# A change to a kernel

A Trainium2 kernel in Tile. Each change is traced through the code before it is run; then its result is given, and at the end why.

## The inputs

From the reference program:

~~~python
D_MODEL = 1024
BATCH = 1
SEQ = 256
DEPTH = 2
GRID_W = 64
CTX_LEN = 256
MLA_HEADS = 8
Q_LORA = 256
KV_LORA = 128
NOPE_DIM = 64
ROPE_DIM = 32
V_DIM = 64
ROPE_THETA = 10000.0
Q_BLOCK = 128
SSD_HEADS = 8
SSD_HEAD_DIM = 64
SSD_INNER = SSD_HEADS * SSD_HEAD_DIM
SSD_GROUPS = 2
SSD_STATE = 64
CONV_W = 5
CHUNK = 128
MLA_COLS = Q_LORA + KV_LORA + ROPE_DIM
XBC_DIM = SSD_INNER + 2 * SSD_GROUPS * SSD_STATE
SSD_COLS = SSD_INNER + XBC_DIM + 2 * SSD_HEADS
IN_COLS = MLA_COLS + SSD_COLS
MIX_WIDTH = MLA_HEADS * V_DIM + SSD_INNER
N_GROUPS = 4
EXPERTS_PER_GROUP = 8
N_EXPERTS = N_GROUPS * EXPERTS_PER_GROUP
TOP_K_INNER = 2
EXPERT_FF = 256
EPS = 1e-6
kernel_name = "hybrid_mla_ssd_hmoe_prefix_dit"
~~~

The reference program's inputs, by name, type and shape:

~~~text
x: float32 [1, 256, 1024]
c: float32 [1, 1024]
ctx: float32 [1, 256, 1024]
c_ctx: float32 [1024]
w_mod: float32 [2, 1024, 6144]
b_mod: float32 [2, 6144]
norm1_g: float32 [2, 1024]
norm2_g: float32 [2, 1024]
w_in: float32 [2, 1024, 1712]
q_norm_g: float32 [2, 256]
w_qb: float32 [2, 256, 768]
kv_norm_g: float32 [2, 128]
w_kvb: float32 [2, 128, 1024]
conv_w: float32 [2, 5, 768]
conv_b: float32 [2, 768]
a_log: float32 [2, 2, 8]
dt_bias: float32 [2, 2, 8]
d_skip: float32 [2, 8]
ssd_norm_g: float32 [2, 512]
w_out: float32 [2, 1024, 1024]
router_w1: float32 [2, 1024, 4]
router_b1: float32 [2, 4]
router_w2: float32 [2, 1024, 32]
router_b2: float32 [2, 32]
w_gate: float32 [2, 32, 1024, 256]
w_up: float32 [2, 32, 1024, 256]
w_down: float32 [2, 32, 256, 1024]
final_g: float32 [1024]
~~~

## The kernel

This version passes the check below. Parts that the changes do not touch are left out, as marked.

~~~python
import concourse.bass as bass
import concourse.tile as tile
from concourse import mybir
F32 = mybir.dt.float32
F32R = mybir.dt.float32r
I32 = mybir.dt.int32
AF = mybir.ActivationFunctionType
ALU = mybir.AluOpType
AX = mybir.AxisListType
PSUM = bass.MemoryType.PSUM
DRAM = bass.MemoryType.DRAM
D = 1024
EPS = 1e-6
ATT_SCALE = 96.0 ** -0.5
NE = 32
CAPS = (64, 32)
RING = 1
WHB = 4
BIG_BUFS = 10
LOOK = 3
BIG = 1.0e30
LOAD_TAGS = ("RBBBBBBBBWWWWBB", "RBBBBBBWWWWBBBB")
RAW = ("RRRBRRR", "RBBRRRR")
H2M = "AVAV"
H2A = "GGGGVVVV"
LTG = ("GV", "GV")
WG = ("GV", "GV")
MG = ("GV", "GV")
XKEY = ("gu", 0, 0)
AHEAD = ((1, "B", 1, 0), (3, "B", 0, 1), (3, "B", 1, 1))
SMALL = ({2: 'ccxx', 3: 'pppq', 4: 'yyqj', 8: 'mmMM'}, {4: 'pppq', 7: 'yyqj', 6: 'ccxx', 10: 'saom', 12: 'MMlh', 16: 'kwtt'})
EARLY = 5
QUARTER = {"c": ("cv", 2), "x": ("xw", 2), "p": ("p", 3), "t": ("pT", 2), "y": ("yt", 2), "j": ("jk", 1), "q": ("xp", 2),
           "b": ("bm", 2), "m": ("sml", 2), "M": ("M", 4), "h": ("hx", 1)}
MTAGS = ("pppt", "tyyx")
MSMALL = 5
MBULK = (1, 0, 1, 0, 1, 0, 1, 0, 1, 0, 0, 0, 0, 0)
WOB = ("WWWW", "WWWW")
FB = (11, 5)
BMK = 6
LATE = ((15, 16, 17), ())
PINM = (False, True)
AH = (3, 2)
LK = (0, 1, 3, 6)
WK = 5
MAN = ((11, 16), (99, 99))
GB = 0
OE = "VVVVGGGG"
PIN0 = True
HB = "GV"
TK = (-1, -1, -1, -1, 0, 1, 2, 3)
EADD = ("GGGGGGGG", "GGGG")
SPOS = (13, 12)
EST = ((1, 1, 1), (1, 1, 1))
ET = mybir.EngineType
TAIL_ENG = {ET.PE, ET.DVE, ET.Activation, ET.Pool}
FIN_ENG = {ET.PE, ET.DVE, ET.Activation, ET.Pool}
ME = {ET.PE}
MODS = (((0, 1), (0, 2), (1, 0)), ((1, 1), (1, 2)))
ATT_W = (70.0, 45.0)
SSD_W = (28.0, 15.0)
MOD_W = (28.0, 18.0)
CPK = {}
# ... lines 64 to 67 left out
CPK_W = _o
KC = {}
# ... lines 70 to 74 left out
KC_W = _o
KC_A = KC["kcos"][0]
RPK_W = 152
def _tile_kernel(tc, A, out, dbg=None):
    nc = tc.nc
    pin = tc.keep_in_program_order
    V, S, G, T = nc.vector, nc.scalar, nc.gpsimd, nc.tensor
    from contextlib import ExitStack, nullcontext
    es = ExitStack()
    cp = es.enter_context(tc.tile_pool(name="const", bufs=1))
    P = es.enter_context(tc.tile_pool(name="main", bufs=1))
    psB = es.enter_context(tc.tile_pool(name="psB", bufs=2, space=PSUM))
    psC = es.enter_context(tc.tile_pool(name="psC", bufs=2, space=PSUM))
    psY = es.enter_context(tc.tile_pool(name="psY", bufs=1, space=PSUM))
    psT = es.enter_context(tc.tile_pool(name="psT", bufs=2, space=PSUM))
    psM = es.enter_context(tc.tile_pool(name="psM", bufs=1, space=PSUM))
    dp = es.enter_context(tc.tile_pool(name="dram", bufs=1, space=DRAM))
    def bk():
        return psB.tile([128, 512], F32, tag="bk", name="bk")
    def sc():
        return psC.tile([128, 512], F32, tag="sc", name="sc")
    def py_():
        return psY.tile([128, 512], F32, tag="py", name="py")
    def tp():
        return psT.tile([128, 512], F32, tag="tp", name="tp")
    def md_():
        return psM.tile([128, 512], F32, tag="md", name="md")
    def big(name, dt=F32):
        return P.tile([128, 2048], dt, tag="big", name=name, bufs=BIG_BUFS)
    def wh(name, dt=F32):
        return P.tile([128, 2048], dt, tag="wh", name=name, bufs=WHB)
    def ringt():
        return P.tile([128, 2048], F32, tag="ring", name="ring", bufs=RING)
    def tw(tag, bufs, name, dt=F32):
        return P.tile([128, 512], dt, tag=tag, name=name, bufs=bufs)
    def t4(name):
        return P.tile([128, D], F32, tag="t4", name=name, bufs=2)
    def sm(shape, tag, bufs=1, dt=F32):
        return P.tile(shape, dt, tag=tag, name=tag, bufs=bufs)
    pinned = [False]
    def rload(src, shape, t=None, after=None):
        n = 1
        for s in shape[1:]:
            n *= s
        v = (wh("wl") if t is None else t)[:, :n]
        if after is not None:
            V.tensor_copy(v[:, 0:1], after)
        d = nc.sync.dma_start(v, src)
        if pinned[0]:
            pin(d)
        if len(shape) == 3:
            v = v.rearrange("p (a b) -> p a b", a=shape[1])
        return v
    def dump(name, ap):
        if dbg is not None and name in dbg:
            nc.gpsimd.dma_start(dbg[name], ap)
    xs = cp.tile([128, 4, D], F32, name="xs")
    kc = cp.tile([128, KC_A + 256], F32, name="kc")
    kd = cp.tile([128, KC_W - KC_A + CPK_W + RPK_W + 128], F32, name="kd")
# ... lines 134 to 137 left out
    ke = cp.tile([128, 544], F32, name="ke")
    rw, ones, rM = ke[:, 0:288].rearrange("p (k e) -> p k e", k=8), ke[:, 288:416], ke[:, 416:544].rearrange("p (t e) -> p t e", t=4)
    cc = cp.tile([128, 8, 2], F32, name="cc")
    csT = kc[:, KC_A:KC_A + 256].rearrange("p (k m) -> p k m", k=8)
    mhalf = cp.tile([128, 8], F32, name="mhalf")
    rev = cp.tile([128, 32], F32, name="rev")
    revb = cp.tile([128, 4], F32, name="revb")
# ... lines 145 to 154 left out
    def kcs(n):
        o, w = KC[n]
        return kd[:, o - KC_A:o - KC_A + w] if o >= KC_A else kc[:, o:o + w]
    def cps(n, l):
        o, w = CPK[n]
        return cpk[:, o + l * (w // 2):o + (l + 1) * (w // 2)]
# ... lines 161 to 167 left out
    def late_consts(after):
        V.tensor_copy(kc[:, 130:131], after)
        V.tensor_copy(rpk[:, 0, 0:1], after)
        rws[0] = rw
        V.tensor_copy(kd[:, 0:1], after)
        V.tensor_copy(rws[0][:, 0, 0:1], after)
        nc.sync.dma_start(kc[:, 130:KC_A], A["kc"][:, 130:KC_A])
        nc.sync.dma_start(kd[:, 0:kd_c], A["kc"][:, KC_A:])
        nc.sync.dma_start(rpk.rearrange("p l c -> p (l c)"), A["rpk"].to_broadcast([128, 152]))
        nc.sync.dma_start(rws[0], A["rw"][0])
    def rstd_of(ss, n, dim, r=None):
        if r is None:
            r = P.tile([128, 8], F32, tag="rstd", name="rstd", bufs=4)[:, :n]
        G.tensor_scalar(r, ss, 1.0 / dim, EPS, op0=ALU.mult, op1=ALU.add)
        G.tensor_tensor(r, r, mhalf[:, :n], op=ALU.pow)
        return r
    modd = {}
    modT = {}
    def mod_norm1(l, pre=()):
        a1 = cp.tile([128, 2, 8], F32, tag="a1", name="a1", bufs=2)
        b1 = cp.tile([128, 2, 8], F32, tag="b1", name="b1", bufs=2)
        modT[l, "a1"], modT[l, "b1"] = a1, b1
        for b in range(8):
            w = pre[b] if b < len(pre) else rload(A["wm0"][l, b], [128, 8, 256], big("wm") if pre else None)
            pm = md_()
            for k in range(8):
                g = k % 4
                T.matmul(pm[32 * g:32 * g + 32, 0:256], csT[:, k, :], w[:, k], start=(k < 4), stop=(k >= 4))
            mr = tw("bm", 2, "mr")[:, 0:256]
            V.tensor_copy(mr, pm[:, 0:256])
            yield 0.9
            pt = tp()
            for s in range(2):
                T.matmul(pt[:, 2 * s:2 * s + 2], mr[:, s * 128:(s + 1) * 128], kcs("sel"), start=True, stop=True)
            V.tensor_scalar(b1[:, :, b], pt[:, 0:2], cps("bsh", l)[:, b:b + 1], None, op0=ALU.add)
            V.tensor_scalar(a1[:, :, b], pt[:, 2:4], cps("bsc", l)[:, b:b + 1], 1.0, op0=ALU.add, op1=ALU.add)
            V.tensor_scalar(a1[:, :, b], a1[:, :, b], cps("n1g", l)[:, b:b + 1], None, op0=ALU.mult)
            yield 0.1
    def qload(src, tags, after=None):
        q = []
        for n, a in enumerate(tags):
# ... lines 209 to 221 left out
            else:
                tag, bufs = QUARTER[a]
                t = P.tile([128, 520], F32, tag=tag, name="we", bufs=bufs)[:, 0:512] if a == "q" else tw(tag, bufs, "we")
            if after is not None:
                G.tensor_copy(t[:, 0:1], after)
            nc.sync.dma_start(t, src[:, n * 512:(n + 1) * 512])
            q.append(t)
        return q
    nmod = [0]
    ahead = {}
    def load_ahead(l, point):
        for p, tag, e, h in AHEAD if l else ():
            if p == point:
                v = rload(A["wgu"][1, e, h], [128, 4, 512], {"R": ringt, "B": lambda: big("we"), "W": lambda: wh("we")}[tag]())
                ahead["gu", e, h] = [v[:, n] for n in range(4)]
    def mod_group(l, i, pre=()):
        if i == 0:
            yield from mod_norm1(l)
            return
        pm = md_()
        q = {}
        def chunk(k, ahead=False):
            if k not in q and k < 8:
                src = A["wmod"][l, i - 1, k]
                if k < len(pre):
                    q[k] = [pre[k][:, g * 512:(g + 1) * 512] for g in range(4)]
                elif l and nmod[0] < MSMALL:
                    q[k] = qload(src, MTAGS[k % 2])
                    nmod[0] += 1
                elif not ahead:
                    w = rload(src, [128, 2048])
                    q[k] = [w[:, g * 512:(g + 1) * 512] for g in range(4)]
            return q.get(k)
        for k in range(8):
            if k == BMK:
                bm = tw("bm", 2, "bm")
                pin(G.memset(bm, 0.0))
                for who in range(2):
                    pin(nc.scalar.dma_start(bm[who:who + 97:32, :], A["bmod"][l, i]))
                if i == 2:
                    n2 = tw("bm", 2, "n2")
                    pin(G.memset(n2, 0.0))
                    for who in range(2):
                        pin(nc.scalar.dma_start(n2[who:who + 33:32, :], A["n2r"][l]))
            w = chunk(k)
            chunk(k + 1, True)
            for g in range(4):
                T.matmul(pm[32 * g:32 * g + 32, :], csT[:, k, :], w[g],
                         start=(k == 0), stop=(k == 7))
            yield 0.94
        mr = bm
        V.tensor_tensor(mr, pm, bm, op=ALU.add)
        if i == 2:
            V.scalar_tensor_tensor(mr[0:64], mr[0:64], 1.0, n2[0:64], op0=ALU.add, op1=ALU.mult)
        dt_ = dp.tile([128, 512], F32, tag=f"modd{l}{i}", name=f"modd{l}{i}")
        nc.gpsimd.dma_start(dt_[:], mr)
        modd[l, i] = dt_
        yield 0.01
        pt = tp()
# ... lines 281 to 284 left out
        d = cp.tile([128, 2, 8], F32, tag=nm, name=nm)
# ... lines 286 to 289 left out
    def mod_bcast(l, name, who, dst):
        i, sec = {"g1": (1, 0), "sh2": (1, 1), "a2": (2, 0), "g2": (2, 1)}[name]
        a = 64 * sec + who
        nc.gpsimd.dma_start(dst.rearrange("p (a b) -> p a b", a=2),
                            modd[l, i][a:a + 33:32, :].unsqueeze(0).to_broadcast([128, 2, 512]))
        return dst
    h2d = {}
    fin = {}
    def weave(*streams):
        live = [[g, 0.0, w] for g, w in streams]
        while live:
            cur = min(live, key=lambda e: e[1] / e[2])
            try:
                cur[1] += next(cur[0])
            except StopIteration:
                live.remove(cur)
    def drain(g):
        for _ in g:
            pass
    def take(g, n):
        for _ in range(n):
            next(g, None)
    def chain(*gens):
        for g in gens:
            yield from g
    def heads(ap):
        return ap.rearrange("p (h d) -> p h d", h=8)
    def hb(ap8):
        return ap8.unsqueeze(2).to_broadcast([128, 8, 64])
    def mixer(l):
# ... lines 320 to 324 left out
        early = [rload(A["wmod"][l, MODS[l][0][1] - 1, k], [128, 2048], big("wm")) for k in range(EARLY * l)]
        mods = chain(*[mod_group(*m, early if i == 0 else ()) for i, m in enumerate(MODS[l])])
        hT, hH, hL, xn = [], [], [], []
        wsrc = [A["wt"][l, 0], A["wt"][l, 1], A["wxbc"][l, 2], A["wxbc"][l, 0], A["wxbc"][l, 1], A["wz"][l, 0], A["wz"][l, 1]]
        wlen = [1728, 1728] + [2048] * 5
        wraw, wspl = [], []
        def loads(n, after=None):
            while len(wraw) < min(n, 7):
                i = len(wraw)
                wraw.append(rload(wsrc[i], [128, wlen[i]], big("wr") if RAW[l][i] == "B" else ringt(), after))
        def split(hi, lo, src, eng=V):
            S.activation(hi, src, AF.Copy)
            eng.tensor_tensor(lo, src, hi.bitcast(F32), op=ALU.subtract)
        def split_next(engs=(V, V)):
            n = len(wspl)
            w = wlen[n] // 2
            h_, l_ = wh("wh", F32R), wh("wl", F32R)
            for c in range(2):
                p = slice(c * w, (c + 1) * w)
                split(h_[:, p], l_[:, p], wraw[n][:, p], engs[c])
            wspl.append((h_[:, 0:2 * w], l_[:, 0:2 * w]))
        def weights(i):
            loads(i + 2)
            while len(wspl) < min(i + 2 - (i == 0), 7):
                split_next()
                loads(len(wspl) + 1)
            return wspl[i]
        def mm3(o, a, b, start, stop):
            T.matmul(o, a[0], b[0], start=start, stop=False)
            T.matmul(o, a[0], b[1], start=False, stop=False)
            T.matmul(o, a[1], b[0], start=False, stop=stop)
# ... lines 356 to 377 left out
        def lows():
            hLt = [big("hL", F32R).rearrange("p (k t) -> p k t", k=4) for _ in range(2)]
            hL.extend(hLt[k // 4][:, k % 4] for k in range(8))
        def transp(k, keep=None):
            pt = tp() if keep is None else keep
            for t in range(4):
                T.transpose(pt[:, t * 128:(t + 1) * 128], xn[t][:, k * 128:(k + 1) * 128], ident)
            if keep is not None:
                return pt
            if l == 0:
                S.activation(hT[k], pt, AF.Copy)
            else:
                modulate(k, pt)
        def modulate(k, src):
            a1, b1 = modT[l, "a1"], modT[l, "b1"]
            h = hT[k] if l == 0 else tw("M", 4, "hf")
            S.activation(h[:, 0:256], src[:, 0:256], AF.Identity, bias=b1[:, 1, k:k + 1], scale=a1[:, 1, k:k + 1])
            V.tensor_scalar(h[:, 256:512], src[:, 256:512], a1[:, 0, k:k + 1], b1[:, 0, k:k + 1],
                            op0=ALU.mult, op1=ALU.add)
            dump(f"hT{l}_{k}", h)
            split(hH[k], hL[k], h)
# ... lines 399 to 407 left out
            def more(n):
                while len(pre) < min(n, 8):
                    pre.append(rload(A["wm0"][0, len(pre)], [128, 8, 256], big("wm")))
# ... lines 411 to 430 left out
            def turn(k, t):
                if t == 0:
                    pk[k] = tp()
                T.transpose(pk[k][:, t * 128:(t + 1) * 128], xn[t][:, k * 128:(k + 1) * 128], ident)
            def scale(t, eng, h=None):
                c = slice(0, D) if h is None else slice(h * 512, (h + 1) * 512)
                if eng is V:
                    V.tensor_scalar(xn[t][:, c], xs[:, t, c], rx[:, t], None, op0=ALU.mult)
                else:
                    S.activation(xn[t][:, c], xs[:, t, c], AF.Copy, scale=rx[:, t])
# ... lines 441 to 491 left out
        def hs_(k, sl):
            return hH[k][:, sl], hL[k][:, sl]
# ... lines 494 to 512 left out
        def g_xbc(order):
            w = None
            for blk in order:
# ... lines 516 to 524 left out
                xp = P.tile([128, 520], F32, tag="xp", name="xp", bufs=2).rearrange("p (a t) -> p a t", a=2)
# ... lines 526 to 555 left out
        def g_z():
            z_ = big("zt") if ctx_out else kvqa[:, 1024:2048]
            zts.append(z_.rearrange("p (t c) -> p t c", t=len(qtiles)))
            for s in range(2):
                w = [w.rearrange("p (k c) -> p k c", k=8) for w in weights(5 + s)]
                for t in qtiles:
                    pm = bk()
                    for k in range(8):
                        mm3(pm[:, 0:256], hs_(k, slice(t * 128, (t + 1) * 128)), [v[:, k] for v in w], k == 0, k == 7)
                    S.activation(zts[0][:, t - qtiles[0], s * 256:(s + 1) * 256], pm[:, 0:256], AF.Silu)
                    yield 2.6
# ... lines 567 to 609 left out
        def cut(src, o, n, pat=None, **kw):
            v = src[:, o:o + n]
            return v if pat is None else v.rearrange(pat, **kw)
# ... lines 613 to 653 left out
        def g_k():
            kTt = big("kT").rearrange("p (i e t) -> p i e t", i=2, e=2)
            kTs.extend(kTt[:, i] for i in range(2))
            vts.append(big("vt").rearrange("p (t c) -> p t c", t=4))
            for i in range(2):
                S.activation(kTs[i][64:128, 0, :], krT[64:128], AF.Copy)
                V.tensor_copy(kTs[i][0:64, 1, :], krT[0:64])
            yield 0.0
        def g_v():
            for t in range(4):
                pm = bk()
                T.matmul(pm, kvaT[:, t * 128:(t + 1) * 128], wkv[:, 512:1024], start=True, stop=True)
                S.activation(vts[0][:, t], pm, AF.Copy)
                yield 0.86
        oTs = []
        def otile(i, t):
            p = t // 2 if l == 0 else 0
            while len(oTs) <= p:
                oTs.append(big("oT"))
            return oTs[p].rearrange("p (k t) -> p k t", k=8)[:, 4 * i:4 * i + 4, (t % 2) * 128:(t % 2 + 1) * 128]
# ... lines 674 to 689 left out
        def scores(kq, t, e):
            kT, qT = kq
            nk = 256 if t < 2 else 512
            pm = sc()
            T.matmul(pm[:, 0:nk], qT[:, e, t * 128:(t + 1) * 128], kT[:, e, 0:nk], start=True, stop=True)
            mx = sm([128, 4], "mx", 4)
            V.reduce_max(mx[:, 1:2], pm[:, 0:nk], axis=AX.X, negate=True)
            p = tw("p", 3, "p")
            S.activation(p[:, 0:nk], pm[:, 0:nk], AF.Exp, bias=mx[:, 1:2], accum_out=mx[:, 2:3])
            V.reciprocal(mx[:, 3:4], mx[:, 2:3])
            V.tensor_scalar(p[:, 0:nk], p[:, 0:nk], mx[:, 3:4], None, op0=ALU.mult)
            return p
        def flip(t, p):
            nk = 256 if t < 2 else 512
            pt = tp()
            for k in range(nk // 128):
                T.transpose(pt[:, k * 128:(k + 1) * 128], p[:, k * 128:(k + 1) * 128], ident)
            pT = tw("pT", 2, "pT")
            S.activation(pT[:, 0:nk], pt[:, 0:nk], AF.Copy)
            return pT
        def attend(a, t, e, pT, py):
            h = 2 * a + e
            nk = 256 if t < 2 else 512
            for k in range(nk // 128):
                T.matmul(py[e * 64:(e + 1) * 64, 0:128], vts[0][:, k, h * 64:(h + 1) * 64], pT[:, k * 128:(k + 1) * 128],
                         start=(k == 0), stop=(k == nk // 128 - 1))
# ... lines 716 to 751 left out
        def g_dt():
# ... lines 753 to 780 left out
            ad = dp.tile([4, 16, 128], F32, tag=f"ad{l}", name=f"ad{l}")
# ... lines 782 to 820 left out
        def g_ssd():
# ... lines 822 to 824 left out
            for t in qtiles:
# ... lines 826 to 862 left out
                for d in range(2):
# ... lines 864 to 869 left out
                    yi = P.tile([128, 520], F32, tag="xp", name="yi", bufs=2)[:, 0:512]
# ... lines 871 to 907 left out
    def route_out(l, oT):
# ... lines 909 to 912 left out
        per = 128 // cap
# ... lines 914 to 916 left out
        if l == 0:
            h2d[l] = dp.tile([nT * 128, D], F32, tag=f"h2d{l}", name=f"h2d{l}")
# ... lines 919 to 923 left out
        R = {}
# ... lines 925 to 957 left out
        def g1_load(who):
            g1[who] = mod_bcast(l, "g1", who, g1t)
# ... lines 960 to 962 left out
        def ab_load(who):
            t_ = abt
            ab[who] = (mod_bcast(l, "a2", who, t_[:, 0:1024]), mod_bcast(l, "sh2", who, t_[:, 1024:2048]))
# ... lines 966 to 969 left out
        sq = sm([128, 4, 1], "sq")
        rbank = md_()
        rb2 = py_()
        prv = {t: (rb2 if t % 2 else rbank)[:, 36 * (t // 2):36 * (t // 2) + 36] for t in qt}
        xTs = {}
        def halves(src, n, th, nh, tl, nl, eng):
            hi = (P.tile([128, 520], F32R, tag=th, name="hi", bufs=nh))[:, 0:n] if th == "xp" else tw(th, nh, "hi", F32R)[:, 0:n]
            lo = (P.tile([128, 520], F32R, tag=tl, name="lo", bufs=nl))[:, 0:n] if tl == "xp" else tw(tl, nl, "lo", F32R)[:, 0:n]
            S.activation(hi, src, AF.Copy)
            eng.tensor_tensor(lo, src, hi.bitcast(F32), op=ALU.subtract)
            return hi, lo
        def mul(t, b, po, tag=("yt", 2)):
            xm[t, b] = tw(*tag, "tmp")
            V.tensor_tensor(xm[t, b], po, g1[1 if t < 2 else 0][:, b * 512:(b + 1) * 512], op=ALU.mult)
        def add(t, b, eng):
            x_ = xs[:, t, b * 512:(b + 1) * 512]
            eng.tensor_tensor(x_, x_, xm.pop((t, b)), op=ALU.add)
        def sqr(t, b):
            S.activation(tw("jk", 1, "junk"), xs[:, t, b * 512:(b + 1) * 512], AF.Square, accum_out=ss2[:, t, b:b + 1])
        def mean(t, b, other):
            G.tensor_scalar((r2 if other else sq)[:, t], ss2[:, t, b:b + 1], 1.0 / D, sq[:, t] if other else EPS,
                            op0=ALU.mult, op1=ALU.add)
        def root(t):
            G.tensor_tensor(r2[:, t], r2[:, t], mhalf[:, 0:1], op=ALU.pow)
        def turn(t, b):
            pt = tp()
            for k in range(4):
                T.transpose(pt[:, k * 128:(k + 1) * 128], xs[:, t, (4 * b + k) * 128:(4 * b + k + 1) * 128], ident)
            pts[t, b] = pt
        def keep(t, b, eng):
            x_ = tw("M", 4, "xT").rearrange("p (k t) -> p k t", k=4)
            src = pts.pop((t, b)).rearrange("p (k t) -> p k t", k=4)
            if eng is V:
                V.tensor_copy(x_, src)
            else:
                S.activation(x_, src, AF.Copy)
            xTs[t, b] = x_
        def rmat(t, b):
            for k in range(4 * b, 4 * b + 4):
                T.matmul(prv[t], xTs[t, b][:, k % 4], rwp[1 if t < 2 else 0][:, k], start=(k == 0), stop=(k == 7))
        xm, pts = {}, {}
        pos = rbank[:, 72:232]
        slt = rbank[:, 232:328]
        oh, oht, hres = {}, [], {}
        lgf, m1f, v8, k8, keyf, Mf, pkf = (R[n] for n in ("lg", "m1", "v8", "k8", "key", "M", "pk"))
        def onehot(t):
            j = t - qt[0]
            for k in range(2):
                if (j % 2, k) == (0, 0):
                    oht.append(tw("pT", 2, "oh"))
                o_ = (j % 2) * 256 + k * 128
                oh[t, k] = oht[-1][:, o_:o_ + 128].rearrange("p (a b) -> p a b", a=per)
                V.tensor_scalar(oh[t, k], iota[:, 0:cap].unsqueeze(1).to_broadcast([128, per, cap]), pkf[:, t, k:k + 1], None, op0=ALU.is_equal)
        def tokens(t):
            j = t - qt[0]
            for k in range(2):
                V.tensor_scalar(R["rv"][:, t, k, 0], keyf[:, t], k8[:, t, k:k + 1], kcs("tok")[:, j:j + 1],
                                op0=ALU.is_equal, op1=ALU.mult)
        def pick(pair):
# ... lines 1029 to 1051 left out
        def before(pair):
            j = pair[0] - qt[0]
            for i in range(j):
                T.matmul(pos[:, 32 * j:32 * j + 64], ones, Mf[:, i:i + 1].to_broadcast([128, 2, 32]), start=(i == 0), stop=False)
        def place(pair):
# ... lines 1057 to 1060 left out
            T.matmul(pp, lt, M, start=(j == 0), stop=False)
            T.matmul(pp[:, 32:64], ones, M[:, 0], start=False, stop=True)
            for t in pair:
                for k in range(2):
# ... lines 1065 to 1082 left out
        def spread(pair):
            j = pair[0] - qt[0]
            for t in pair:
                for k in range(2):
                    T.matmul(slt[:, 32 * (j // 2):32 * (j // 2) + 32], oh[t, k].rearrange("p a b -> p (a b)"), R["rv"][:, t, k, 0],
                             start=(t % 2 == 0 and k == 0), stop=(t % 2 == 1 and k == 1))
            if j == 0:
                V.tensor_copy(R["sA"], slt[:, 0:32])
        def h2a(t, b, eng):
            c = slice(b * 512, (b + 1) * 512)
            a2b = ab[1 if t < 2 else 0][0]
            if b == 0:
                hres[t] = t4("h2")
                dump(f"x1_{l}_{t}", xs[:, t])
            h2 = hres[t]
            if eng is V:
                V.scalar_tensor_tensor(h2[:, c], xs[:, t, c], r2[:, t], a2b[:, c], op0=ALU.mult, op1=ALU.mult)
            else:
                S.activation(h2[:, c], xs[:, t, c], AF.Copy, scale=r2[:, t])
        def h2p(t, b):
            c = slice(b * 512, (b + 1) * 512)
            if b == 0:
                hres[t] = t4("h2")
            G.tensor_tensor(hres[t][:, c], xs[:, t, c], ab[1 if t < 2 else 0][0][:, c], op=ALU.mult)
        def h2s(t, b):
            h2 = hres[t][:, b * 512:(b + 1) * 512]
            S.activation(h2, h2, AF.Copy, scale=r2[:, t])
        def h2m(t, b):
            c = slice(b * 512, (b + 1) * 512)
            G.tensor_tensor(hres[t][:, c], hres[t][:, c], ab[1 if t < 2 else 0][0][:, c], op=ALU.mult)
        def h2b(t, b, eng):
            c = slice(b * 512, (b + 1) * 512)
            eng.tensor_tensor(hres[t][:, c], hres[t][:, c], ab[1 if t < 2 else 0][1][:, c], op=ALU.add)
        def h2w(t):
            (nc.sync if t < 2 else nc.scalar).dma_start(h2d[l][t * 128:(t + 1) * 128, :], hres[t])
            dump(f"h2_{l}_{t}", hres[t])
        def emit_h2(pair):
            for t in pair:
                m = S if H2M[t] == "A" else V
                for b in range(2):
                    h2a(t, b, m)
                    if m is S:
                        h2m(t, b)
                    h2b(t, b, V if H2A[2 * t + b] == "V" else G)
                h2w(t)
        prev = None
        for pair in pairs:
            last = pair[0] == 2
            banks = {}
            def prod(k, t, b, ops):
                o2, w2 = ops
                if k == 0:
                    banks[b, t] = sc() if b else bk()
                tk = slice((t - pair[0]) * 128, (t - pair[0] + 1) * 128)
                for n, (x, y) in enumerate(((0, 0), (0, 1), (1, 0))):
                    T.matmul(banks[b, t], o2[x][:, tk], w2[b][y], start=(k == 0 and n == 0), stop=(k == 7 and n == 2))
            held = None
            for k in range(8):
                o2 = halves(oT[pair[0] // 2 - qt[0] // 2][:, k], 256, "cv", 2, "xp", 2, G if prev and OE[k] == "G" else V)
                if last and k == 7:
                    lo = P.tile([128, D], F32R, tag="t4", name="lo", bufs=2)
# ... lines 1144 to 1188 left out
        with tc.manual_schedule(engines=TAIL_ENG):
# ... lines 1190 to 1250 left out
        def gates():
            V.tensor_tensor(e4[:, tq], lgf[:, tq, 0:4], m1f[:, tq].to_broadcast([128, nT, 4]), op=ALU.subtract)
            V.tensor_tensor(dv[:, tq], v8[:, tq, 1:2], v8[:, tq, 0:1], op=ALU.subtract)
            S.activation(e4[:, tq], e4[:, tq], AF.Exp)
            S.activation(gt[:, 1], dv[:, tq], AF.Exp)
            V.reduce_sum(pt_[:, tq], e4[:, tq], axis=AX.X)
            V.tensor_scalar(dv[:, tq], gt[:, 1], 1.0, None, op0=ALU.add)
            V.tensor_tensor(pt_[:, tq], pt_[:, tq], dv[:, tq], op=ALU.mult)
            V.reciprocal(gt[:, 0], pt_[:, tq])
            V.tensor_tensor(gt[:, 1], gt[:, 1], gt[:, 0], op=ALU.mult)
        R["gates"] = gates
        if l:
            for t in (2, 3):
                hres[t] = t4("h2")
                dump(f"x1_{l}_{t}", xs[:, t])
                S.activation(hres[t], xs[:, t], AF.Copy, scale=r2[:, t])
        R.update(pos=pos, slt=slt, oh=oh, hres=hres, cap=cap, per=per, nT=nT, qt=qt, onehot=onehot, tokens=tokens)
        return R
    def moe(l, R):
        cap, per, nT, qt = R["cap"], R["per"], R["nT"], R["qt"]
        nb = NE // per
        t0 = qt[0]
        lastl = l == 1
        seq = []
        def add_gu(b, part):
            ex = list(range(b * per, (b + 1) * per))
            if per == 2:
                seq.extend(("gu", e, part) for e in ex)
            else:
                seq.extend(("gu", e, h) for h in range(2) for e in ex[2 * part:2 * part + 2])
        def add_dn(b):
            hs = (0, 1) if lastl and b == nb - 1 else (2,)
            seq.extend(("dn", e, h) for h in hs for e in range(b * per, (b + 1) * per))
        add_gu(0, 0)
        add_gu(0, 1)
        for b in range(nb):
            if b + 1 < nb:
                add_gu(b + 1, 0)
            add_dn(b)
            if b + 1 < nb:
                add_gu(b + 1, 1)
        loaded = {}
        seen = set()
        ptr = [0]
        if l:
            assert all(k in seq for k in ahead)
            loaded.update(ahead)
            seen.update(ahead)
        nslot = [0]
        def load(i, after=None):
            key = seq[i]
            seen.add(key)
            src = A["wgu"][l, key[1], key[2]] if key[0] == "gu" else A["wdn"][l, key[1]]
            if key[0] == "dn" and key[2] < 2:
                w = loaded.get(("dn", key[1], 2))
                if w is None:
                    w = {"B": big, "W": wh, "R": lambda n: ringt()}[LOAD_TAGS[l][nslot[0] % len(LOAD_TAGS[l])]]("we")
                    nslot[0] += 1
                    w = w.rearrange("p (k c) -> p k c", k=2)
                    loaded["dn", key[1], 2] = w
                hs_ = slice(key[2] * 512, (key[2] + 1) * 512)
                nc.sync.dma_start(w[:, :, hs_], src.rearrange("p (k c) -> p k c", k=2)[:, :, hs_])
# ... lines 1313 to 1322 left out
        def ensure(n):
            while ptr[0] < min(n, len(seq)):
                if seq[ptr[0]] not in seen:
                    load(ptr[0])
                ptr[0] += 1
        def get(*key):
            if key not in loaded:
                ensure(seq.index(key) + 1)
            return loaded.pop(key)
        slt, pos, oh = R["slt"], R["pos"], R["oh"]
        cmi = sm([128, 1], "cmi", 1, I32)
        def count():
            pc = pos[:, 128:160]
            for i, t in enumerate(qt):
                T.matmul(pc, ones, R["M"][:, t], start=(i == 0), stop=(i == nT - 1))
            cmx = sm([128, 1], "cmx")
            V.reduce_max(cmx, pc, axis=AX.X)
            V.tensor_copy(cmi, cmx)
        if l:
            count()
        seen.update(seq[i] for i in list(SMALL[l]) + list(LATE[l]))
# ... lines 1344 to 1385 left out
        def slots():
            R["gates"]()
            if l:
                for t in qt:
                    R["onehot"](t)
                    R["tokens"](t)
            for t in qt:
                for k in range(2):
                    V.tensor_scalar(rv[:, t, k, 1], key[:, t], k8[:, t, k:k + 1], gt4[:, k, t], op0=ALU.is_equal, op1=ALU.mult)
            n = 0
            for t in qt:
                for k in range(2):
                    T.matmul(slt[:, 32 if l else 64:96], oh[t, k].rearrange("p a b -> p (a b)"),
                             rv[:, t, k, 0 if l else 1:2].rearrange("p c e -> p (c e)"), start=(n == 0), stop=(n == 2 * nT - 1))
                    n += 1
            for e in range(per):
                rows = slice(e * cap, (e + 1) * cap)
                V.tensor_copy(gs[rows, 0:nb], sv[rows, 2, :, e])
                if l:
                    V.tensor_copy(tid[rows, 0, 0:nb], sv[rows, 1, :, e])
                else:
                    V.tensor_tensor(tid[rows, 0, 0:nb], sv[rows, 1, :, e], R["sA"][rows].rearrange("p (b e) -> p b e", e=per)[:, :, e], op=ALU.add)
        S.activation(sm([128, 1], "warm"), mhalf[:, 0:1], AF.Silu)
        g2 = {}
        if l == 0:
            g2t = big("g2")
        for who in ((1, 0) if l == 0 else (0,)):
# ... lines 1413 to 1415 left out
            else:
                g2[who] = []
                for h in range(2):
                    g2[who].append(tw("bm", 2, "g2"))
                    a = 64 + 32 * h + who
                    nc.gpsimd.dma_start(g2[who][h], modd[l, 2][a:a + 1, :].to_broadcast([128, 512]))
        fg = xs[:, 0]
        xgT, Pm, pgs, sgs, pds, yss = {}, {}, {}, {}, {}, {}
        comb = [iter(())]
        def step(n=1):
            for _ in range(n):
                next(comb[0], None)
        def stage_b(b):
            xg = xgs.pop(b)
            h_ = []
            for kk in range(2):
                pt = tp()
                x_ = tw("M", 4, "xgT").rearrange("p (k t) -> p k t", k=4)
                for k in range(4):
                    c = slice((4 * kk + k) * 128, (4 * kk + k + 1) * 128)
                    p_ = pt[:, k * 128:(k + 1) * 128]
                    if l:
                        for j, t in enumerate(qt):
                            T.matmul(p_, R["hres"][t][:, c], xg[j], start=(j == 0), stop=(j == nT - 1))
                        a2, b2 = modT[l, "a2"], modT[l, "sh2"]
                        n = 4 * kk + k
                        if k % 2:
                            S.activation(x_[:, k], p_, AF.Identity, bias=b2[:, 0, n:n + 1], scale=a2[:, 0, n:n + 1])
                        else:
                            V.tensor_scalar(x_[:, k], p_, a2[:, 0, n:n + 1], b2[:, 0, n:n + 1], op0=ALU.mult, op1=ALU.add)
                    else:
                        T.transpose(p_, xg[:, c], ident)
                if l == 0:
                    if kk:
                        S.activation(x_, pt.rearrange("p (k t) -> p k t", k=4), AF.Copy)
                    else:
                        V.tensor_copy(x_, pt.rearrange("p (k t) -> p k t", k=4))
                h_.append(x_)
                step(EST[l][0])
            xgT[b] = h_
        def stage_c(b, part):
            if part == 0:
                pgs[b] = bk()
            pg = pgs[b]
            ex = list(range(b * per, (b + 1) * per))
            if per == 2:
                todo = [(part, list(range(2)))]
            else:
                todo = [(h, [2 * part, 2 * part + 1]) for h in range(2)]
            for half, which in todo:
                w = {i: get("gu", ex[i], half) for i in which}
                for k in range(4):
                    for i in which:
                        c = slice(i * cap, (i + 1) * cap)
                        T.matmul(pg[c], xgT[b][half][:, k, c], w[i][k], start=(half == 0 and k == 0), stop=(half == 1 and k == 3))
                    step(EST[l][1])
        def stage_d1(b):
            pg = pgs.pop(b)
            sa = tw("pT", 2, "sa")
            S.activation(sa[:, 0:256], pg[:, 0:256], AF.Silu)
            V.tensor_tensor(sa[:, 0:256], sa[:, 0:256], pg[:, 256:512], op=ALU.mult)
            sgs[b] = sa
        def stage_d2(b):
            sa = sgs[b]
            pt = tp()
            for k in range(2):
                T.transpose(pt[:, k * 128:(k + 1) * 128], sa[:, k * 128:(k + 1) * 128], ident)
            V.tensor_copy(sa[:, 256:512], pt[:, 0:256])
        def stage_d3(b):
            aT = sgs.pop(b)[:, 256:512].rearrange("p (k t) -> p k t", k=2)
            pd = [sc(), sc()]
            pds[b] = pd
            ex = list(range(b * per, (b + 1) * per))
            if lastl and b == nb - 1:
                for h in range(2):
                    for i in range(per):
                        w = get("dn", ex[i], h)
                        for k in range(2):
                            c = slice(i * cap, (i + 1) * cap)
                            T.matmul(pd[h][c], aT[:, k, c], w[2 * k + h], start=(k == 0), stop=(k == 1))
                        yield
                return
            for i0 in range(0, per, 2):
                w = {i: get("dn", ex[i], 2) for i in (i0, i0 + 1)}
                for h in range(2):
                    for k in range(2):
                        for i in (i0, i0 + 1):
                            c = slice(i * cap, (i + 1) * cap)
                            T.matmul(pd[h][c], aT[:, k, c], w[i][2 * k + h], start=(k == 0), stop=(k == 1))
                        step(EST[l][2])
            yield
        def stage_p(b):
            Pm[b] = tw("p", 3, "P", F32R)
            for j in range(nT):
                V.tensor_scalar(Pm[b][:, j * 128:(j + 1) * 128], iota, tid[:, j, b:b + 1], None, op0=ALU.is_equal)
        def stage_y(b, hs=(0, 1)):
            pd = pds[b]
            ys = []
            for h in hs:
                yh = tw("cv", 2, "yh", F32R)
                yl = tw("xw", 2, "yl", F32R)
                S.activation(yh, pd[h], AF.Copy, scale=gs[:, b:b + 1])
                V.scalar_tensor_tensor(yl, pd[h], gs[:, b:b + 1], yh.bitcast(F32), op0=ALU.mult, op1=ALU.subtract)
                ys.append((yh, yl))
            yss[b] = ys
        def stage_e(b, hs=(0, 1), eng=None, alt=False):
            ys = yss.pop(b)
            pm = Pm[b]
            for n, (j, h) in enumerate([(j, h) for h in hs for j in range(nT)]):
                t = qt[j]
                pc = py_() if n % 2 else md_()
                T.matmul(pc, pm[:, j * 128:(j + 1) * 128], ys[h][0], start=True, stop=False)
                T.matmul(pc, pm[:, j * 128:(j + 1) * 128], ys[h][1], start=False, stop=True)
                hs_ = slice(h * 512, (h + 1) * 512)
                tmp = tw("yt", 2, "tmp")
                V.tensor_tensor(tmp, pc, g2[1 if t < 2 else 0][h], op=ALU.mult)
                (eng or (V if EADD[l][n] == "V" or alt and n % 2 else G)).tensor_tensor(xs[:, t, hs_], xs[:, t, hs_], tmp, op=ALU.add)
                yield
        ssx = sm([128, 4, 2], "ssx")
        rx = sm([128, 4, 1], "rx")
        def sqr(t, h, src):
            S.activation(tw("jk", 1, "junk"), src, AF.Square, accum_out=ssx[:, t, h:h + 1])
            G.tensor_scalar(rx[:, t], ssx[:, t, h:h + 1], 1.0 / D, rx[:, t] if h else EPS, op0=ALU.mult, op1=ALU.add)
            if h:
                G.tensor_tensor(rx[:, t], rx[:, t], mhalf[:, 0:1], op=ALU.pow)
        def fold(b, who):
            y = tw("bm", 2, "yf")
            V.scalar_tensor_tensor(y, pds[b][1], gs[:, b:b + 1], g2[who][1], op0=ALU.mult, op1=ALU.mult)
            return y
        def finish(b):
# ... lines 1546 to 1548 left out
            stage_d1(b)
            stage_p(b)
            stage_d2(b)
            d3 = stage_d3(b)
            if lastl:
                take(d3, per)
                stage_y(b, (0,))
                yield
                e = stage_e(b, (0,), V)
                xf = {}
                for t in qt:
# ... lines 1560 to 1564 left out
                pf = {}
                for n in range(per):
                    if n in (1, 2):
                        t = qt[n - 1]
                        pf[t] = bk()
                        T.matmul(pf[t], ident, xs[:, t, 512:1024], start=True, stop=False)
                    next(d3)
                y = fold(b, 0)
                for j, t in enumerate(qt):
                    T.matmul(pf[t], pm[:, j * 128:(j + 1) * 128], y, start=False, stop=True)
                for t in qt:
                    sqr(t, 1, pf[t])
# ... lines 1577 to 1583 left out
                return
            drain(d3)
            drain(comb[0])
            yield
            y = {}
            tm, pc = {}, {}
            def heads_():
                stage_y(b, (0,))
                for who in (1, 0):
                    y[who] = fold(b, who)
            def low(t):
                ys = yss[b][0]
                po = py_() if t % 2 else tp()
                T.matmul(po, Pm[b][:, t * 128:(t + 1) * 128], ys[0], start=True, stop=False)
                T.matmul(po, Pm[b][:, t * 128:(t + 1) * 128], ys[1], start=False, stop=True)
                tm[t] = tw(*(("yt", 2) if t % 2 else ("xw", 2)), "tmp")
                V.tensor_tensor(tm[t], po, g2[1 if t < 2 else 0][0], op=ALU.mult)
            def high(t):
                pc[t] = bk()
                T.matmul(pc[t], pm[:, t * 128:(t + 1) * 128], y[1 if t < 2 else 0], start=True, stop=True)
            def add(t, h):
                x_ = xs[:, t, h * 512:(h + 1) * 512]
                (V if h or t == 3 else G).tensor_tensor(x_, x_, pc[t] if h else tm[t], op=ALU.add)
                S.activation(tw("jk", 1, "junk"), x_, AF.Square, accum_out=ssx[:, t, h:h + 1])
            def mean(t, h):
                end = h != (t == 3)
                G.tensor_scalar(rx[:, t], ssx[:, t, h:h + 1], 1.0 / D, rx[:, t] if end else EPS, op0=ALU.mult, op1=ALU.add)
                if end:
                    G.tensor_tensor(rx[:, t], rx[:, t], mhalf[:, 0:1], op=ALU.pow)
            fin.update(heads=heads_, low=low, high=high, add=add, mean=mean, rx=rx)
        stage_b(0)
        stage_c(0, 0)
        slots()
        for j in range(1, nT):
            V.tensor_scalar(tid[:, j, 0:nb], tid[:, 0, 0:nb], -128.0 * j, None, op0=ALU.add)
        stage_c(0, 1)
        for b in range(nb - 1):
            stage_d1(b)
            if b + AH[l] < nb:
                gather(b + AH[l])
            if lastl and b == 2:
                nc.gpsimd.dma_start(fg, A["fg"].to_broadcast([128, D]))
            if b == FB[l]:
                drain(comb[0])
                fallback(l, R, gt4, cmi)
            with tc.manual_schedule(engines=ME) if MAN[l][0] <= b < MAN[l][1] else nullcontext():
                stage_p(b)
                stage_b(b + 1)
                stage_d2(b)
                stage_c(b + 1, 0)
                drain(stage_d3(b))
                drain(comb[0])
                stage_y(b)
                if b == nb - 2:
                    comb[0] = stage_e(b, alt=not lastl)
                stage_c(b + 1, 1)
                if b < nb - 2:
                    comb[0] = stage_e(b)
        drain(comb[0])
        drain(finish(nb - 1))
        pinned[0] = False
        for t in qt:
            dump(f"x2_{l}_{t}", xs[:, t])
    def fallback(l, R, gt4, cmi):
        cap, nT, qt, pk, key, k8 = R["cap"], R["nT"], R["qt"], R["pk"], R["key"], R["k8"]
        t0 = qt[0]
        tq = slice(t0, 4)
        cnt = nc.values_load(cmi[0:1, 0:1], min_val=0, max_val=512)
        with tc.If(cnt > cap):
            rv = P.tile([128, 520], F32, tag="xp", name="fv", bufs=2)[:, 0:512].rearrange("p (t k c e) -> p t k c e", t=4, k=2, c=2)
# ... lines 1654 to 1662 left out
            V.tensor_tensor(ge_[:, tq], rv[:, tq, 0, 1], rv[:, tq, 1, 1], op=ALU.add)
            for j, t in enumerate(qt):
                hf = []
                for kk in range(2):
# ... lines 1667 to 1675 left out
                    for k in range(4):
# ... lines 1677 to 1680 left out
                        else:
                            V.tensor_copy(hk[:, k], p_)
                    hf.append(hk)
                with tc.For_i(0, NE, 1) as e:
                    one = sm([128, NE], "fone")
                    gc = sm([128, 1], "fgc")
                    nc.sync.dma_start(one, A["kc"][bass.ds(e, 1), 0:NE].to_broadcast([128, NE]))
                    V.tensor_tensor(gx[:, t], ge_[:, t], one, op=ALU.mult)
                    V.reduce_sum(gc, gx[:, t], axis=AX.X)
                    pg = bk()
                    for k in range(8):
                        w = tw("M", 4, "wg")
                        nc.sync.dma_start(w, A["wgu"][l, bass.ds(e, 1), k // 4, :, (k % 4) * 512:(k % 4 + 1) * 512].rearrange("o p f -> p (o f)"))
                        T.matmul(pg, hf[k // 4][:, k % 4], w, start=(k == 0), stop=(k == 7))
                    sa = tw("jk", 1, "sa")
                    S.activation(sa[:, 0:256], pg[:, 0:256], AF.Silu)
                    V.tensor_tensor(sa[:, 0:256], sa[:, 0:256], pg[:, 256:512], op=ALU.mult)
                    pt = tp()
                    for k in range(2):
                        T.transpose(pt[:, k * 128:(k + 1) * 128], sa[:, k * 128:(k + 1) * 128], ident)
                    V.tensor_copy(sa[:, 256:512], pt[:, 0:256])
                    for h in range(2):
                        hs_ = slice(h * 512, (h + 1) * 512)
# ... lines 1704 to 1713 left out
    for l in range(2):
        oT = mixer(l)
        R = route_out(l, oT)
        moe(l, R)
    es.close()
def _arrays(inputs):
# ... lines 1720 to 1750 left out
    gu = np.stack([f["w_gate"], f["w_up"]], 3)
# ... lines 1752 to 1761 left out
    kcn["iota"] = np.tile(np.arange(128, dtype=f32), (128, 1))
    inv = f32(10000.0) ** (-np.arange(8, dtype=f32) / f32(8))
    row, cl = np.repeat(np.arange(4), 64), np.tile(np.arange(64), 4)
# ... lines 1765 to 1779 left out
def _build(nc, arrays, dbg_shapes=None):
    A = {k: nc.dram_tensor(k, v.shape, mybir.dt.from_np(v.dtype), kind="ExternalInput").ap() for k, v in arrays.items()}
    out = nc.dram_tensor("out", (256, D), F32, kind="ExternalOutput").ap()
    dbg = {k: nc.dram_tensor("dbg_" + k, s, F32, kind="ExternalOutput").ap() for k, s in (dbg_shapes or {}).items()}
    with tile.TileContext(nc) as tc:
        _tile_kernel(tc, A, out, dbg)
def kernel(**inputs):
    import concourse.bacc as bacc
    from concourse.bass_utils import run_bass_kernel_spmd
    arrays = _arrays(inputs)
    nc = bacc.Bacc("TRN2", target_bir_lowering=False, num_devices=1)
    _build(nc, arrays)
    r = run_bass_kernel_spmd(nc, [arrays], core_ids=[0])
    return r.results[0]["out"].reshape(1, 256, D)
~~~

## The check

Each version is built for the chip and then run in the instruction-level simulator with its race detector on. The run must end, and the outputs must be finite and agree with the reference within bounds. A version can fail by a data race, a semaphore race, a deadlock, NaN or inf, wrong values, a read of memory that it has not written, or a refusal by the build. The simulator fills memory that was never written with NaN and refuses most reads of bytes that still belong to an earlier tile. Tile gives a tile its slot at its first write; tiles of one tag take their slots in the order in which the code first writes them, while other ready work may be reordered; a deadlock over slots is found when the kernel is built. The race detector takes semaphore waits and drains, with what follows from them, as order. Queue order serves between TensorE's matmuls and transposes, except in the row-tile case below; on another engine it does not order a compute instruction's write after an earlier compute instruction's read, whatever the distance. It also counts as data races, when nothing orders them, two engines on one PSUM bank and 32-partition quadrant, reads included; two matmuls from different row tiles of one tiling mode into one bank and quadrant; and two Pool instructions in which different Q7 cores both read or both write the same 16 partitions, the cores being counted from each operand's start partition. A wait on an engine's compute instruction covers its earlier compute instructions. Most reads of SBUF or PSUM bytes last written under another tensor's name are refused, padding included.

## Change 1, to the kernel above

~~~diff
--- before.py
+++ after.py
@@ -43,7 +43,7 @@
 AH = (3, 2)
 LK = (0, 1, 3, 6)
 WK = 5
-MAN = ((11, 16), (99, 99))
+MAN = ((0, 99), (99, 99))
 GB = 0
 OE = "VVVVGGGG"
 PIN0 = True
@@ -51,7 +51,7 @@
 TK = (-1, -1, -1, -1, 0, 1, 2, 3)
 EADD = ("GGGGGGGG", "GGGG")
 SPOS = (13, 12)
-EST = ((1, 1, 1), (1, 1, 1))
+EST = ((0, 0, 0), (1, 1, 1))
 ET = mybir.EngineType
 TAIL_ENG = {ET.PE, ET.DVE, ET.Activation, ET.Pool}
 FIN_ENG = {ET.PE, ET.DVE, ET.Activation, ET.Pool}
@@ -252,7 +252,7 @@
                     w = rload(src, [128, 2048])
                     q[k] = [w[:, g * 512:(g + 1) * 512] for g in range(4)]
             return q.get(k)
-        for k in range(8):
+        for k in range(0, 8, 2):
             if k == BMK:
                 bm = tw("bm", 2, "bm")
                 pin(G.memset(bm, 0.0))
@@ -263,12 +263,13 @@
                     pin(G.memset(n2, 0.0))
                     for who in range(2):
                         pin(nc.scalar.dma_start(n2[who:who + 33:32, :], A["n2r"][l]))
-            w = chunk(k)
-            chunk(k + 1, True)
-            for g in range(4):
-                T.matmul(pm[32 * g:32 * g + 32, :], csT[:, k, :], w[g],
-                         start=(k == 0), stop=(k == 7))
-            yield 0.94
+            ws = [chunk(k), chunk(k + 1)]
+            chunk(k + 2, True)
+            for n, w in enumerate(ws):
+                for g in range(4):
+                    T.matmul(pm[32 * g:32 * g + 32, :], csT[:, k + n, :], w[g],
+                             start=(k + n == 0), stop=(k + n == 7))
+            yield 1.88
         mr = bm
         V.tensor_tensor(mr, pm, bm, op=ALU.add)
         if i == 2:
@@ -1523,7 +1524,7 @@
             pm = Pm[b]
             for n, (j, h) in enumerate([(j, h) for h in hs for j in range(nT)]):
                 t = qt[j]
-                pc = py_() if n % 2 else md_()
+                pc = (py_() if n % 2 else md_()) if l else (md_, py_, bk)[n % 3]()
                 T.matmul(pc, pm[:, j * 128:(j + 1) * 128], ys[h][0], start=True, stop=False)
                 T.matmul(pc, pm[:, j * 128:(j + 1) * 128], ys[h][1], start=False, stop=True)
                 hs_ = slice(h * 512, (h + 1) * 512)
@@ -1611,6 +1612,8 @@
                 if end:
                     G.tensor_tensor(rx[:, t], rx[:, t], mhalf[:, 0:1], op=ALU.pow)
             fin.update(heads=heads_, low=low, high=high, add=add, mean=mean, rx=rx)
+        man = nullcontext() if l else tc.manual_schedule(engines=ME)
+        man.__enter__()
         stage_b(0)
         stage_c(0, 0)
         slots()
@@ -1626,19 +1629,35 @@
             if b == FB[l]:
                 drain(comb[0])
                 fallback(l, R, gt4, cmi)
-            with tc.manual_schedule(engines=ME) if MAN[l][0] <= b < MAN[l][1] else nullcontext():
+            if l == 0:
                 stage_p(b)
                 stage_b(b + 1)
+                step(2)
                 stage_d2(b)
+                step(2)
                 stage_c(b + 1, 0)
                 drain(stage_d3(b))
                 drain(comb[0])
                 stage_y(b)
                 if b == nb - 2:
-                    comb[0] = stage_e(b, alt=not lastl)
+                    comb[0] = stage_e(b, alt=True)
                 stage_c(b + 1, 1)
                 if b < nb - 2:
                     comb[0] = stage_e(b)
+                continue
+            stage_p(b)
+            stage_b(b + 1)
+            stage_d2(b)
+            stage_c(b + 1, 0)
+            drain(stage_d3(b))
+            drain(comb[0])
+            stage_y(b)
+            if b == nb - 2:
+                comb[0] = stage_e(b)
+            stage_c(b + 1, 1)
+            if b < nb - 2:
+                comb[0] = stage_e(b)
+        man.__exit__(None, None, None)
         drain(comb[0])
         drain(finish(nb - 1))
         pinned[0] = False
~~~

### Trace

1. The hunks in the diff's order.
 - `MAN[0]` becomes (0, 99), and the loop no longer reads it.
 - `EST[0]` becomes (0, 0, 0), so `step(EST[0][i])` advances nothing in layer 0.
 - `mod_group` walks k = 0, 2, 4, 6 and handles two chunks per trip. It touches `pm` (psM "md"), "wh" tiles, the quarter tags and `bm`/`n2`.
 - `stage_e` in layer 0 rotates md, py and bk (psM 1 slot, psY 1, psB 2).
 - `man` opens a PE manual schedule before `stage_b(0)` in layer 0 and closes it after the loop.
 - The loop body splits by layer, with two `step(2)` calls added in layer 0. Layer 1 keeps its old body.

2. Indices in `mod_group`. For k = 0, `ws` is chunks 0 and 1, then `chunk(2, True)`. For k = 6, `ws` is chunks 6 and 7, then `chunk(8, True)`. Can chunk 8 index outside `wmod`? `if k not in q and k < 8` skips it and `q.get(8)` is None, which is discarded. `BMK = 6` is still visited, so `bm` is made before `V.tensor_tensor(mr, pm, bm...)`.

3. Accumulation. `start=(k + n == 0)` holds only for chunk 0 and `stop=(k + n == 7)` only for chunk 7. Within chunk 0 the four g values write partitions 0, 32, 64 and 96, each once with start. The Trainium skill's PSUM page says that start clears bits per bank and written quadrant, so quadrant g=1 is not disturbed by g=0. The term order is the same as before, so the values are unchanged.

4. Quarter tags in layer 1. Does the further lookahead allocate "p" three times while an older chunk still holds all three? Group (1,1) has `pre` for chunks 0 to 4 (`EARLY * l` = 5).
 - Trip k=4: chunk 4 from `pre`, chunk 5 by `qload` with "tyyx" (count 1), chunk 6 ahead with "pppt" (count 2). Held: p 3 of 3, pT 2 of 2, yt 2 of 2, xw 1 of 2.
 - Trip k=6: chunk 7 "tyyx" (count 3). Its pT and yt slots come from chunk 5, whose matmuls were emitted in the previous trip.
 - Group (1,2), k=0: chunk 0 "pppt" (4), chunk 1 "tyyx" (5). `chunk(2, True)` then finds `nmod[0] < MSMALL` false and `not ahead` false, so it allocates nothing.
 The first two counts fit, and every later reuse follows an emitted reader.

5. "wh" slots. Two `rload` calls now come before any matmul of the pair, while the mixer can hold four `wh` tiles as two hi/lo pairs. Can chunk k+1's tile block chunk k? Chunk k's tile is written first, and its matmuls need only `csT`, that tile and `pm`. After them its slot frees and chunk k+1 can take it. No matmul of chunk k reads the second tile, and no printed `manual_schedule` surrounds `mod_group`. The second load now stands earlier among the sync loads, which may be pinned through `pinned[0]`. It waits for no more than chunk k's own matmuls.

6. Generator advances. Half as many yields means that any count-based `take` of `mods` in omitted lines advances further per call, and the weave interleaves differently. The callers are not all printed; the yielded cost doubles, so the weave rate is kept. No printed line depends on an exact yield count.

7. bk rotation in layer 0. `stage_e` has 8 trips (h 0, 1 over t 0..3): md, py, bk, md, py, bk, md, py. For a middle block such as b = 5:
 - `stage_d1(5)` reads `pgs[5]` for the last time.
 - The two steps after `stage_b(6)` run n = 0, 1, and the two after `stage_d2(5)` run n = 2, 3. So n=2 takes a bk.
 - `stage_c(6, 0)` takes bk for `pgs[6]`.
 - `drain(comb[0])` runs n = 4..7, and n=5 takes bk from n=2, whose reader `V.tensor_tensor(tmp, pc, ...)` is emitted already.
 `pgs[6]` stays live with one other, so at most two are needed. On PE in program order each waiting write depends on readers emitted before it.

8. The ends. At b = 0 `comb` is `iter(())`, so the four steps do nothing. At b = 14 `stage_e(14, alt=True)` is made before `stage_c(15, 1)`, whose steps are zero. All eight trips run in the drain after the loop, n=2 and n=5 sharing the slot beside `pgs[15]`. `finish(15)` then reads `pgs[15]` in `stage_d1`. The old code also drained `comb` before `finish`.

9. md and py at the first combine. Does e(0) at b = 1 meet `rbank` or `rb2` still needed? `slt` is last written in `slots()`, and the `tid` and `gs` copies are in the same function, before the loop. The fallback takes `pk`, `key` and `k8`, not the banks. Tile orders the releases.

10. PE program order from `stage_b(0)`. A deadlock could come from a PE instruction waiting, directly or through the data it reads, on a slot that only a later PE instruction frees. `SMALL[0]` places early weights in shared tags.
 - seq 8 ("mmMM") is gu of expert 2, part 1, used in `stage_c(1, 1)`. It holds two M slots, `xgT[0]` the other two. `stage_b(1)` needs two, freed by `stage_c(0, 0)` and `stage_c(0, 1)`, which are earlier on PE.
 - seq 3 ("pppq") ends in `stage_c(0, 1)`, before `stage_p(0)`.
 - seq 4 ("yyqj") ends in `stage_c(1, 0)` at b = 0; the first "yt" `tmp` comes at b = 1.
 - seq 2 ("ccxx") ends in `stage_c(0, 1)`, before `stage_y(0)`.
 - The two "oh" tiles in pT end in `slots()`, before `sa` of block 0.

11. Weight order. `seq` gives gu(b+1, 0), dn(b), gu(b+1, 1), and PE meets `stage_c(b+1, 0)`, `stage_d3(b)`, `stage_c(b+1, 1)`. These agree. `gather` and part of `load` are left out, so the full "big" occupancy cannot be formed.

12. Other slots in layer 0. `Pm` has 3 p slots: `Pm[b-1]` and `Pm[b]` are both live. `stage_y(b)` writes cv and xw only after e(b-1) is drained, so two of each suffice. `pd` takes both sc banks after `stage_y(b-1)` has read the old pair. Moving the steps leaves these orders intact.

13. The fallback at b = 11 now lies inside `man`; earlier it lay outside every manual region of the loop. It holds `tc.If` and `tc.For_i`. Is program order on PE harmful there? The printed body goes matmul into `pg`, Silu, transpose, copy, each depending only on earlier PE work. `drain(comb[0])` precedes it and `pgs[11]` was popped. Whether the builder takes control flow inside a manual region is shown by no printed line. It stays a residual risk and no finding.

14. Operands and values. bk, md and py tiles are all [128, 512] F32 in PSUM, read by V, never by G; the G addition reads SBUF `tmp`. The sum into `xs` keeps its per-block order, as e(b-1) is drained before e(b) exists.

15. Weighing. No certain fault was found. The riskiest new access is n=5's bk write beside the live `pgs[b+1]` under PE program order, closed by the `V.tensor_tensor(tmp, pc, ...)` of n=2 emitted before it. What remains is the If inside the manual region, the unprinted "big" occupancy and the changed weave, each a possible build-time refusal or deadlock. The forecast is a pass.

Verdict before the run: it passes the check (chance of passing: 75 in 100).

### Result

The version passed the check. It also gave the right result on a Trainium2 chip.

## Why change 1 passed

A near version deadlocked:

~~~text
DeadlockException: Deadlock detected!
Tile rv_7124 (needed by I-7624, InstTensorScalarPtr from kernel.py::1026) is waiting for a slot of tag 'hx' of pool 'main' (bufs=1); all of that tag's slots are held by we_7508.
Tile we_7831 (needed by I-7832, InstDMACopy from kernel.py::122) is waiting for a slot of tag 'big' of pool 'main' (bufs=10); all of that tag's slots are held by we_7467, we_7469, we_7471, we_7516, we_7518, we_7520, we_7803, we_7805, we_7807, we_7827.
Tile we_7951 (needed by I-7952, InstDMACopy from kernel.py::122) is waiting for a slot of tag 'wh' of pool 'main' (bufs=4); all of that tag's slots are held by we_7522, we_7524, we_7526, we_7528.
[cut]
~~~

From that version to this one (the hunks that bear on the fault; 13 others are left out):

~~~diff
--- before.py
+++ after.py
@@ -1610,15 +1613,12 @@
                     G.tensor_tensor(rx[:, t], rx[:, t], mhalf[:, 0:1], op=ALU.pow)
             fin.update(heads=heads_, low=low, high=high, add=add, mean=mean, rx=rx)
-        man = tc.manual_schedule(engines=ME) if l else nullcontext()
+        man = nullcontext() if l else tc.manual_schedule(engines=ME)
         man.__enter__()
         stage_b(0)
         stage_c(0, 0)
-        if l:
-            stage_c(0, 1)
         slots()
         for j in range(1, nT):
             V.tensor_scalar(tid[:, j, 0:nb], tid[:, 0, 0:nb], -128.0 * j, None, op0=ALU.add)
-        if l == 0:
-            stage_c(0, 1)
+        stage_c(0, 1)
         for b in range(nb - 1):
             stage_d1(b)
~~~

The place that could most easily have broken is the PE order around `slots()`. In layer 1, `slots()` first writes `rv` in `R["tokens"](t)`, and its `slt` matmuls read it. The line that keeps it right is `man = nullcontext() if l else tc.manual_schedule(engines=ME)`.

The near version had `tc.manual_schedule(engines=ME) if l`. Its message says that rv_7124 waits for the one 'hx' slot, held by we_7508. The only printed `h` in `SMALL` is `12: 'MMlh'` of layer 1. Index 12 follows 4+4+4 gate/up entries, so it is the down weight of expert 0, read in `stage_d3(0)`. That function is emitted after `slots()`. With PE held to program order, those matmuls stand behind `slt` matmuls that need `rv`, which needs the slot they would free. The 'big' and 'wh' waits are likely followers.

Here layer 1 leaves PE free, so `stage_d3(0)`, whose data do not come from `slots()`, can go first. Layer 0 is ordered, but `SMALL[0]` has no `h`, and `spread` already reads `rv` in `route_out`. The rule is in the message and the stated slot behaviour.

The trace in hindsight. Step 10 decided it: it tested PE program order against the slots of `SMALL[0]`, and its indices 2, 3, 4 and 8 recount correctly. It left out `rv` and tag "hx", and no step says why layer 1 must stay unordered.

Step 13 is false in "each depending only on earlier PE work": the matmul into `pg` also reads `w`, loaded by `nc.sync.dma_start(w, ...)`.

Step 6 rested on unprinted callers and step 11 on the left-out `gather` and the left-out part of `load`. The build and run settle the doubts about 'big' occupancy, the weave, and the `tc.If` inside the manual region being accepted. Whether the fallback branch was executed is not shown.

To carry over. When an engine is put under a manual schedule, check each one-slot tag whose holder is freed by a later instruction of that engine while an earlier instruction there reads a tile still waiting for that slot.
